# A change to a kernel

A Trainium2 kernel in Tile for eight cores. Each change is traced through the code before it is run; then its result is given, and at the end why.

## The inputs

From the reference program:

~~~python
D_MODEL = 1024
BATCH = 1
SEQ = 1024
DEPTH = 1
ATTN_HEADS = 8
HEAD_DIM = 64
KV_GROUPS = 2
HEADS_PER_GROUP = ATTN_HEADS // KV_GROUPS
ATTN_DIM = ATTN_HEADS * HEAD_DIM
KV_DIM = KV_GROUPS * HEAD_DIM
N_NSA_BRANCHES = 3
CMP_BLOCK = 32
CMP_STRIDE = 16
CMP_HIDDEN = 2 * HEAD_DIM
SLC_BLOCK = 64
N_SELECT = 16
WINDOW = 512
Q_BLOCK = 64
FORCE_BONUS = 1000.0
RWKV_HEADS = 8
RWKV_HEAD_DIM = 64
RWKV_DIM = RWKV_HEADS * RWKV_HEAD_DIM
W_LORA = 64
A_LORA = 64
G_LORA = 128
RWKV_MIX_DIM = 3 * RWKV_DIM + W_LORA + A_LORA + G_LORA
N_BRANCHES = 2
D_FF = 4 * D_MODEL
NSA_DIM = ATTN_DIM + 6 * KV_DIM + N_NSA_BRANCHES * ATTN_HEADS
PROJ_DIM = NSA_DIM + RWKV_MIX_DIM + N_BRANCHES * D_MODEL
RMS_EPS = 1e-6
GN_EPS = 64e-5
NEG_INF = -1e30
kernel_name = "nsa_rwkv7_gated_hybrid"
~~~

The reference program's inputs, by name, type and shape, before any split over the cores:

~~~text
x: bfloat16 [1, 1024, 1024]
mix_norm: bfloat16 [1, 1024]
w_in: bfloat16 [1, 1024, 5144]
q_gain: bfloat16 [1, 64]
k_gain: bfloat16 [1, 3, 64]
cmp_pos: bfloat16 [1, 2, 32, 64]
cmp_w1: bfloat16 [1, 2, 2048, 128]
cmp_w2: bfloat16 [1, 2, 128, 64]
w_attn_branch: bfloat16 [1, 512, 1024]
tok_mix: bfloat16 [1, 1792]
w0: bfloat16 [1, 512]
w_lora_up: bfloat16 [1, 64, 512]
a0: bfloat16 [1, 512]
a_lora_up: bfloat16 [1, 64, 512]
g_lora_up: bfloat16 [1, 128, 512]
k_k: bfloat16 [1, 512]
k_a: bfloat16 [1, 512]
r_k: bfloat16 [1, 8, 64]
ln_x_w: bfloat16 [1, 512]
ln_x_b: bfloat16 [1, 512]
w_rwkv_branch: bfloat16 [1, 512, 1024]
w_out: bfloat16 [1, 1024, 1024]
ffn_norm: bfloat16 [1, 1024]
w_ffn_up: bfloat16 [1, 1024, 4096]
w_ffn_down: bfloat16 [1, 4096, 1024]
~~~

## The kernel

This version passes the check below. Parts that the changes do not touch are left out, as marked.

~~~python
import contextlib
import math
import ml_dtypes
import numpy as np
import concourse.bass as bass
from concourse import mybir
ALL = ("core_a", "core_b", "hbm")
F32 = mybir.dt.float32
BF16 = mybir.dt.bfloat16
F16 = mybir.dt.float16
ACT = mybir.ActivationFunctionType
ALU = mybir.AluOpType
AX = mybir.AxisListType
GROUP = [list(range(8))]
NEG = -1.0e30
DECAY = math.exp(-0.5)
SMALL_M = -1.0e7
def input_shard_spec():
    return {
        "x": (None, ALL, None),
        "w_lora_up": (None, None, ALL),
        "a_lora_up": (None, None, ALL),
# ... lines 23 to 30 left out
    }
def _constants():
    i = np.arange(128)
    t, s = np.meshgrid(i, i)
# ... lines 35 to 72 left out
def kernel(tc, ins, outs):
    nc = tc.nc
    out = outs[0]
    PE, V, A, G, SY = nc.tensor, nc.vector, nc.scalar, nc.gpsimd, nc.sync
    def mm(o, l, r, start=True, stop=True):
        PE.matmul(o, lhsT=l, rhs=r, start=start, stop=stop, skip_group_check=True)
    pid = nc.partition_id()
# ... lines 80 to 82 left out
    with st:
        cp = st.enter_context(tc.tile_pool(name="cp", bufs=1))
        bg = st.enter_context(tc.tile_pool(name="bg", bufs=5))
        ps2 = st.enter_context(tc.tile_pool(name="ps2", bufs=2, space=bass.MemoryType.PSUM))
        ps1 = st.enter_context(tc.tile_pool(name="ps1", bufs=3, space=bass.MemoryType.PSUM))
        pso = st.enter_context(tc.tile_pool(name="pso", bufs=1, space=bass.MemoryType.PSUM))
        wks = contextlib.ExitStack()
        wk = wks.enter_context(tc.tile_pool(name="wk", bufs=1))
        lnexp = []
        def PO(shape, dt=F32):
            return pso.tile(shape, dt, tag="po", name="po")
        def act0(inst):
            for e in lnexp:
                tc.add_manual_dep(inst.ins, e.ins.name,
                                  mybir.DependencyInfo(mybir.DependencyClass.NoSync, mybir.DependencyReason.DATA),
                                  reason="one table load")
            return inst
        def P1(shape, dt=F32):
            return ps1.tile(shape, dt, tag="p1", name="p1")
        def P2(shape, dt=F32):
            return ps2.tile(shape, dt, tag="p2", name="p2")
        def T(name, shape, dt, pool=None):
            return (pool or cp).tile(shape, dt, name=name)
# ... lines 106 to 109 left out
        pL = phL.enter_context(tc.tile_pool(name="phL", bufs=1, side="right"))
        p1p = ph1.enter_context(tc.tile_pool(name="ph1", bufs=1))
        xo = T("xo", [128, 1024], BF16)
        SY.dma_start(out=xo[:], in_=ins["x"][0])
        mnb = T("mnb", [128, 8], BF16)
        A.dma_start(out=mnb[:], in_=ins["mix_norm"][0].rearrange("(k p) -> p k", p=128))
        cst = T("cst", [128, cdata.shape[1]], BF16)
        A.dma_start(out=cst[:, 0:256], in_=ctab[:, 0:256])
        lw = T("lw", [128, 64], BF16)
        A.dma_start(out=lw[0:64, :], in_=ins["w_lora_up"][0])
        A.dma_start(out=lw[64:128, :], in_=ins["a_lora_up"][0])
        lg = T("lg", [128, 64], BF16)
        A.dma_start(out=lg[:], in_=ins["g_lora_up"][0])
        def C(k):
            o, n = coff[k]
            return cst[:, o:o + n]
        mkt = T("mkt", [1, 8], F32)
        marks = []
        SYNC = mybir.DependencyInfo(mybir.DependencyClass.Sync, mybir.DependencyReason.DATA)
        def mark():
            trig = [i for i in nc.cur_bb.bb.instructions if "HostgenTrigger" in type(i).__name__ or "HostgenTrigger" in str(i)][-1]
            with tc.issue_after(trig):
                m = G.memset(mkt[:, len(marks):len(marks) + 1], 0.0)
            marks.append(m)
        def hold(dma):
            tc.add_manual_dep(dma.ins, marks[-1].ins.name, SYNC, reason="after the exchange")
        wv = w_in.rearrange("(kt p) c -> p kt c", p=128)
        wL = p1p.tile([128, 8, 256], BF16, name="wL", tag="wL")
# ... lines 138 to 141 left out
        SY.dma_start(out=wR[:, :, 192:256], in_=wv[:, :, bass.ds(pid * 64, 64)])
        def col(ap):
            return ap.rearrange("(p o) -> p o", o=1)
        lo64 = slice(0, 64)
        NV = 40
        vb = T("vb", [128, NV], BF16)
        vf = T("vf", [128, NV], F32)
# ... lines 149 to 160 left out
        epst = T("epst", [128, 4], F32)
        V.memset(epst[:, 0:1], 1e-6)
        V.memset(epst[:, 1:2], -0.5)
        V.memset(epst[:, 2:3], 8.0 * math.log(2.0))
        V.tensor_copy(out=mnf[:], in_=mnb[:])
        mu = ins["tok_mix"][0]
        lo64 = slice(0, 64)
        ld = G.dma_start
        ld(out=vb[lo64, 16:19], in_=mu[0:1536].rearrange("(j c) -> c j", c=512)[bass.ds(pid * 64, 64), :])
# ... lines 170 to 172 left out
        ld(out=vb[lo64, 28:29], in_=col(ins["r_k"][0].flatten()))
        def vec(j, r=slice(0, 128)):
            return vf[r, j:j + 1]
        def rsqrt(o, i):
            G.tensor_tensor(out=o, in0=i, in1=epst[0:i.shape[0], 1:2].to_broadcast(list(i.shape)), op=ALU.pow)
        identh = T("identh", [128, 128], F16)
        V.tensor_copy(out=identh[:], in_=C("ident"))
        onesh = T("onesh", [128, 128], F16)
        V.tensor_copy(out=onesh[:], in_=C("blockones"))
        ssq = T("ssq", [128, 2], F32)
        scr = p1p.tile([128, 1024], BF16, name="scr", tag="scr")
        A.activation(scr[:], xo[:], ACT.Square, accum_out=ssq[:, 0:1])
        V.tensor_scalar(out=ssq[:, 0:1], in0=ssq[:, 0:1], scalar1=1.0 / 1024, scalar2=1e-6, op0=ALU.mult, op1=ALU.add)
        rsqrt(ssq[:, 1:2], ssq[:, 0:1])
        dg = T("dg", [128, 128], F16, p1p)
        V.tensor_scalar(out=dg[:], in0=C("ident"), scalar1=ssq[:, 1:2], scalar2=None, op0=ALU.mult)
        uo = [T("uo%d" % h, [128, 4, 128], F16, p1p) for h in range(2)]
        wKV = T("wKV", [128, 8, 768], BF16, p1p)
        sqk_ = T("sqk_", [128, 256], F16, p1p)
        rsk = T("rsk", [128, 256], F32, p1p)
        gk = T("gk", [128, 2, 3, 128], F16, p1p)
        lo_ = T("lo_", [128, 2, 128], F16, p1p)
        kvR = T("kvR", [128, 8, 2, 3, 128], F16, pL)
        w1 = T("w1", [128, 32, 128], BF16, pL)
        wG = T("wG", [128, 8, 260], BF16, p1p)
        uT = [T("uT%d" % h, [128, 8, 4, 128], F16, p1p) for h in range(2)]
        for h in range(2):
# ... lines 200 to 202 left out
            V.tensor_tensor(out=uo[h][:], in0=pt[:], in1=mnf[:, 4 * h:4 * h + 4].unsqueeze(2).to_broadcast([128, 4, 128]), op=ALU.mult)
            with tc.collective(replica_groups=GROUP, shared_outs=[uT[h][:]], sems=1, stream="u%d" % h) as cc:
                (rv,) = cc.sems
                cc.remote_dma_broadcast_einops(uT[h][:], uo[h][:], remote_sem=rv, repeat="R p k t -> S p R k t")
                cc.wait_inc(rv, 16, acquire=[uT[h][:]])
        mark()
        V.tensor_copy(out=vb[64:128, 16:19], in_=vb[0:64, 16:19])
        V.tensor_copy(out=vb[64:128, 24:29], in_=vb[0:64, 24:29])
        V.tensor_copy(out=vb[64:128, 22:24], in_=vb[0:64, 22:24])
        V.tensor_copy(out=vf[:, 16:21], in_=vb[:, 16:21])
        V.tensor_copy(out=vf[:, 24:29], in_=vb[:, 24:29])
        V.tensor_copy(out=vf[:, 22:24], in_=vb[:, 22:24])
        V.tensor_copy(out=vf[:, 8:16], in_=vb[:, 8:16])
        V.tensor_scalar(out=vf[:, 29:34], in0=vb[:, 16:21], scalar1=-1.0, scalar2=1.0, op0=ALU.mult, op1=ALU.add)
        V.tensor_scalar(out=vf[:, 34:36], in0=vb[:, 24:26], scalar1=0.5, scalar2=None, op0=ALU.mult)
        V.tensor_scalar(out=vf[:, 36:37], in0=vb[:, 27:28], scalar1=0.5, scalar2=None, op0=ALU.mult)
        V.tensor_scalar(out=vf[:, 37:38], in0=vb[:, 27:28], scalar1=-0.5, scalar2=1.0, op0=ALU.mult, op1=ALU.add)
        V.tensor_scalar(out=vf[64:128, 38:39], in0=vb[64:128, 21:22], scalar1=0.125, scalar2=None, op0=ALU.mult)
# ... lines 221 to 226 left out
        lor = T("lor", [128, 2, 1026], F16, p1p)
        G.memset(lor[:, :, 0:2], 0.0)
        pl = P1([128, 2, 128])
        for j in range(2):
            for kt in range(8):
                mm(pl[:, j, :], wL[:, kt, 128 * j:128 * j + 128], uo[kt // 4][:, kt % 4, :], kt == 0, kt == 7)
        A.activation(lo_[:], pl[:], ACT.Copy)
        lview = lor[:, :, 2:1026].rearrange("p j (r t) -> p j r t", t=128)
        with tc.collective(replica_groups=GROUP, shared_outs=[lview], sems=1, stream="l") as cc:
            (rv,) = cc.sems
            cc.remote_dma_broadcast_einops(lview, lo_[:], remote_sem=rv, repeat="R p j t -> S p j R t")
            cc.wait_inc(rv, 16, acquire=[lview])
        def proj(c0):
            p = P2([128, 1024])
            for kh in range(2):
                for h in range(2):
                    for kt in range(4 * kh, 4 * kh + 4):
                        mm(p[:, 512 * h:512 * h + 512], wR[:, kt, c0:c0 + 128],
                           uT[kh][:, 4 * h:4 * h + 4, kt % 4, :], kt == 0, kt == 7)
            return p
# ... lines 247 to 250 left out
        for j, nm in ((1, "k"), (0, "r")):
            for h in range(2):
                A.activation(psh[nm][64 * h:64 * h + 64, 2:514], p[64 * j:64 * j + 64, 512 * h:512 * h + 512], ACT.Copy)
        q3 = [T("q%d" % b, [66, 1024], F16) for b in range(3)]
        p = proj(128)
        for h in range(2):
            A.activation(psh["v"][64 * h:64 * h + 64, 2:514], p[0:64, 512 * h:512 * h + 512], ACT.Copy)
        rq = slice(64, 128)
        sq = p1p.tile([128, 1024], F16, name="sqq", tag="scr")
        A.activation(sq[rq, :], p[rq, :], ACT.Square, scale=0.125)
        rs_t = p1p.tile([128, 1024], F32, name="rs_t", tag="wL")
# ... lines 262 to 266 left out
        V.scalar_tensor_tensor(out=q3[0][0:64, :], in0=p[rq, :], scalar=vec(38, rq),
                               in1=rs_t[rq, :], op0=ALU.mult, op1=ALU.mult)
# ... lines 269 to 276 left out
        for kt in range(8):
# ... lines 278 to 292 left out
        with tc.collective(replica_groups=GROUP, shared_outs=[kvR[:]], sems=1, stream="k") as cc:
            (rv,) = cc.sems
            cc.remote_dma_broadcast_einops(kvR[:], gk[:], remote_sem=rv, repeat="R p g a t -> S p R g a t")
            cc.wait_inc(rv, 16, acquire=[kvR[:]])
        mark()
        tail = False
        def wload(src, pool=None):
            t_ = (pool or bg).tile([128, 8, 1024], BF16, tag="big", name="big")
            d_ = SY.dma_start(out=t_[:], in_=src)
            if pool is None and not tail:
                hold(d_)
            return t_
        kt8 = lambda ap: ap.rearrange("(kt p) c -> p kt c", p=128)
        wab = bg.tile([128, 8, 1024], BF16, tag="big", name="big")
        hold(SY.dma_start(out=wab[:, 0:4, :], in_=kt8(ins["w_attn_branch"][0])))
        hold(SY.dma_start(out=wab[:, 4:8, :], in_=kt8(ins["w_rwkv_branch"][0])))
        wo = wload(kt8(ins["w_out"][0]))
        up_src = lambda j: kt8(ins["w_ffn_up"][0])[:, :, 1024 * j:1024 * j + 1024]
        dn_src = lambda j: kt8(ins["w_ffn_down"][0][1024 * j:1024 * j + 1024, :])
        wup = [wload(up_src(j)) for j in range(3)]
        ksT = T("ksT", [66, 1024], F16)
        kwT = T("kwT", [66, 1024], F16)
        kcT = T("kcT", [66, 64], F16)
# ... lines 316 to 318 left out
        for t_ in (ksT, kwT, kcT):
            G.memset(t_[64:66, :], 256.0)
        G.memset(kcT[0:64, :], 0.0)
        gv = nc.vector.partition_id() // 4
        own = lambda r, a_: kvR[r, :, bass.ds(gv, 1), a_, :].squeeze(2)
        t8 = lambda ap: ap.rearrange("p (r t) -> p r t", t=128)
        rkv_sel = []
        rkv_sel.append(lambda: V.tensor_copy(out=t8(kv[:]), in_=own(slice(0, 128), 1)))
# ... lines 327 to 329 left out
        mix = {}
# ... lines 331 to 343 left out
        V.tensor_scalar(out=rn[:], in0=pk[:], scalar1=1e-24, scalar2=None, op0=ALU.max)
# ... lines 345 to 347 left out
        for j in range(2):
# ... lines 349 to 351 left out
            lm.append(m)
        act0(A.activation(lm[0][0:64, :], lm[0][0:64, :], ACT.Tanh))
        act0(A.activation(lm[1][:], lm[1][:], ACT.Tanh, scale=0.5))
        V.tensor_scalar(out=lm[1][:], in0=lm[1][:], scalar1=0.5, scalar2=0.5, op0=ALU.mult, op1=ALU.add)
        sgs = T("sgs", [128, 8, 260], F16, p1p)
        gts = T("gts", [128, 8, 3], F32)
        for i in range(8):
            pt = P2([128, 260])
            for kt in range(8):
                mm(pt[:, 0:259], uT[kt // 4][:, i, kt % 4, :], wG[:, kt, 0:259], kt == 0, kt == 7)
            act0(A.activation(sgs[:, i, 0:259], pt[:, 0:259], ACT.Tanh, scale=0.5))
        V.tensor_scalar(out=sgs[:, :, 0:259], in0=sgs[:, :, 0:259], scalar1=0.5, scalar2=0.5, op0=ALU.mult, op1=ALU.add)
        V.tensor_copy(out=gts[:], in_=sgs[:, :, 256:259])
        sg = T("sg", [128, 8, 2, 128], F16)
        with tc.collective(replica_groups=GROUP, shared_outs=[sg[:]], sems=1, stream="g") as cc:
            (rv,) = cc.sems
            cc.remote_dma_broadcast_einops(sg[:], sgs[:, :, 0:256].rearrange("p i (b c) -> p i b c", b=2), remote_sem=rv,
                                           rearrange="R p S b c -> S p R b c")
            cc.wait_inc(rv, 16, acquire=[sg[:]])
        ph1.close()
        ph2 = contextlib.ExitStack()
        rk = ph2.enter_context(tc.tile_pool(name="rk", bufs=1, reuse_waits="tile"))
        pha = contextlib.ExitStack()
        ident = C("ident")
        def R(name, shape, dt):
            return rk.tile(shape, dt, name=name)
        rec = [T("rec%d" % b, [128, 8, 64], BF16) for b in range(2)]
        def a2a(dst, src, stream):
            with tc.collective(replica_groups=GROUP, shared_outs=[dst[:]], sems=1, stream=stream) as cc:
                (rv,) = cc.sems
                inc = cc.remote_dma_broadcast_einops(dst[:], src[:], remote_sem=rv, rearrange="R p S f -> S p R f")
                cc.wait_inc(rv, 16, acquire=[dst[:]])
        sgf = lambda b, ns: sg[:, ns.start // 128:ns.stop // 128, b, :]
        def branch(b, dst, pool):
            pt = pool([128, 4, 128], BF16)
            rv = rec[b][:].rearrange("p a b -> p (a b)")
            for k in range(4):
                PE.transpose(pt[:, k, :], rv[:, 128 * k:128 * k + 128], ident)
            yT = T("yT%d" % b, [128, 4, 128], BF16)
            V.tensor_copy(out=yT[:], in_=pt[:])
            for n in range(2):
                ns = slice(512 * n, 512 * n + 512)
                p = pool([128, 512])
                for k in range(4):
                    mm(p[:], yT[:, k, :], wab[:, 4 * b + k, ns], k == 0, k == 3)
                V.tensor_tensor(out=dst[:, ns].rearrange("p (r c) -> p r c", c=128),
                                in0=p[:].rearrange("p (r c) -> p r c", c=128), in1=sgf(b, ns), op=ALU.mult)
        gT = R("gT", [128, 8, 64], F32)
        pg = P1([128, 8, 64])
        for i in range(8):
            mm(pg[:, i, :], lm[1][:, i * 128:(i + 1) * 128], lg[:])
        A.activation(gT[:], pg[:], ACT.Copy)
        za, aa = R("zw", [128, 512], F32), R("za", [128, 512], F32)
        for j, dst in enumerate((za, aa)):
            pz = P1([128, 512])
            r = slice(64 * j, 64 * j + 64)
            for h in range(2):
                mm(pz[64 * h:64 * h + 64, :], lw[r, :], lm[0][r, 512 * h:512 * h + 512])
            A.activation(dst[:], pz[:], ACT.Tanh, scale=0.5, bias=vec(34 + j))
        ldc = za
        V.tensor_scalar(out=ldc[:], in0=za[:], scalar1=-0.5 * DECAY, scalar2=-0.5 * DECAY, op0=ALU.mult, op1=ALU.add)
        cm = R("cm", [128, 4, 128], F32)
        G.memset(cm[:], 1.0)
        G.memset(cm[:, :, 0:1], 0.0)
        L = rk.tile([128, 4, 128], F32, name="L", tag="t2")
        f2 = lambda t: t[:].rearrange("p a b -> p (a b)")
        V.tensor_tensor_scan(out=f2(L), data0=f2(cm), data1=ldc[:], initial=0.0, op0=ALU.mult, op1=ALU.add)
        lmid = R("lmid", [128, 4, 1], F32)
        V.tensor_copy(out=lmid[:], in_=L[:, :, 63:64])
        V.tensor_tensor(out=L[:], in0=L[:], in1=lmid[:].to_broadcast([128, 4, 128]), op=ALU.subtract)
        Lp = R("Lp", [128, 512], F32)
        V.tensor_tensor(out=Lp[:], in0=f2(L), in1=ldc[:], op=ALU.subtract)
        Ep, En, Em = rk.tile([128, 512], F32, name="Ep", tag="t0"), rk.tile([128, 512], F32, name="En", tag="t1"), Lp
        A.activation(Ep[:], f2(L), ACT.Exp)
        A.activation(En[:], f2(L), ACT.Exp, scale=-1.0)
        A.activation(Em[:], Lp[:], ACT.Exp)
        fc = R("fc", [128, 4], F32)
        lm2 = R("lm2", [128, 4], F32)
        G.memset(lm2[:], 0.0)
        V.tensor_copy(out=lm2[:, 0:3], in_=lmid[:, 1:4, 0])
        V.tensor_copy(out=lm2[0:64, 3:4], in_=lmid[64:128, 0, :])
        V.tensor_tensor(out=fc[:], in0=lm2[:], in1=L[:, :, 127], op=ALU.add)
        anc_a = A.activation(fc[:], fc[:], ACT.Exp)
        kk = rn
        V.scalar_tensor_tensor(out=kk[:], in0=mix["k"][:], scalar=vec(26), in1=rn[:], op0=ALU.mult, op1=ALU.mult)
        AR = R("AR", [128, 4, 2, 128], BF16)
        v3 = lambda t: t[:].rearrange("p (a b) -> p a b", a=4)
        V.scalar_tensor_tensor(out=AR[:, :, 0, :], in0=v3(kk), scalar=-1.0, in1=v3(Em), op0=ALU.mult, op1=ALU.mult)
        V.tensor_tensor(out=AR[:, :, 1, :], in0=v3(mix["r"]), in1=v3(Ep), op=ALU.mult)
        km = R("km", [128, 512], F32)
        V.tensor_scalar(out=km[:], in0=aa[:], scalar1=vec(36), scalar2=vec(37), op0=ALU.mult, op1=ALU.add)
        V.tensor_tensor(out=km[:], in0=km[:], in1=mix["k"][:], op=ALU.mult)
        sa = aa
        V.tensor_scalar(out=sa[:], in0=aa[:], scalar1=0.5, scalar2=0.5, op0=ALU.mult, op1=ALU.add)
        V.tensor_tensor(out=sa[:], in0=sa[:], in1=kk[:], op=ALU.mult)
        Bt = R("Bt", [128, 4, 128], BF16)
        V.tensor_tensor(out=f2(Bt), in0=sa[:], in1=En[:], op=ALU.mult)
        Kt = R("Kt", [128, 4, 128], BF16)
        V.tensor_tensor(out=f2(Kt), in0=km[:], in1=En[:], op=ALU.mult)
        rkb = R("rkb", [128, 4, 128], BF16)
        anc_v = V.scalar_tensor_tensor(out=f2(rkb), in0=km[:], scalar=vec(28), in1=mix["r"][:], op0=ALU.mult, op1=ALU.mult)
        vb16 = R("vb16", [128, 512], BF16)
        G.tensor_copy(out=vb16[:], in_=mix["v"][:])
        TM = {}
        for nm, src in (("K", lambda j: Kt[:, j, :]), ("B", lambda j: Bt[:, j, :]),
# ... lines 457 to 468 left out
        AAV = TM["AAV"]
# ... lines 470 to 473 left out
        V.tensor_copy(out=bon[:].rearrange("p h j -> p j h"), in_=pb[:].rearrange("p (j h) -> p j h", h=2))
        amask = C("amask").rearrange("p (a b) -> p a b", a=2)
        AM = R("AM", [128, 8, 4, 128], BF16)
# ... lines 477 to 487 left out
        X = rk.tile([128, 8, 128], F16, name="X")
        XT = rk.tile([128, 8, 128], F16, name="XT")
# ... lines 490 to 498 left out
        for l in range(1, 7):
            b = 1 << l
            Y1 = rk.tile([128, 8, 128], F16, name="Y1", tag="Y1", bufs=2)
# ... lines 502 to 528 left out
        V.tensor_copy(out=AAV[:, :, 1, :], in_=p[:])
        GH = R("GH", [128, 8, 2, 64], BF16)
# ... lines 531 to 543 left out
        PT = R("PT", [128, 4, 64], BF16)
        V.tensor_tensor(out=PT[:], in0=pP[:], in1=C("eye64").unsqueeze(1).to_broadcast([128, 4, 64]), op=ALU.add)
        fQ = R("fQ", [128, 4, 64], F32)
        V.tensor_tensor(out=fQ[:], in0=pQ[:], in1=fc[:].unsqueeze(2).to_broadcast([128, 4, 64]), op=ALU.mult)
        RG = R("RG", [128, 4, 128], BF16)
        V.tensor_tensor(out=RG[:], in0=pR[:], in1=AR[:, :, 1, :], op=ALU.add)
        Z = R("Z", [128, 4, 64], BF16)
# ... lines 551 to 566 left out
        G.tensor_tensor(out=wg[:], in0=gT[:], in1=row8(1), op=ALU.mult)
        bv = rk.tile([128, 8, 64], F32, name="bv", tag="t2")
        G.tensor_tensor(out=bv[:], in0=TM["V"][:], in1=bc(bon[:].rearrange("p h j -> p (h j)")), op=ALU.mult)
        G.tensor_tensor(out=bv[:], in0=bv[:], in1=row8(2), op=ALU.add)
        G.tensor_tensor(out=bv[:], in0=bv[:], in1=gT[:], op=ALU.mult)
        mean = R("mean", [128, 8], F32)
        yc = rk.tile([128, 8, 64], F32, name="yc", tag="t0")
# ... lines 574 to 586 left out
        ysq = rk.tile([128, 8, 64], F32, name="ysq", tag="t1")
        A.activation(ysq[:], yc[:], ACT.Square)
        var = R("var", [128, 8], F32)
        V.tensor_reduce(out=var[:], in_=ysq[:], axis=AX.X, op=ALU.add)
        V.tensor_scalar(out=var[:], in0=var[:], scalar1=1.0 / 64, scalar2=64e-5, op0=ALU.mult, op1=ALU.add)
        rsqrt(var[:], var[:])
        V.tensor_tensor(out=yc[:], in0=yc[:], in1=wg[:], op=ALU.mult)
        V.tensor_tensor(out=yc[:], in0=yc[:], in1=bc(var[:]), op=ALU.mult)
        ybb = R("ybb", [128, 8, 64], BF16)
        V.tensor_tensor(out=ybb[:], in0=yc[:], in1=bv[:], op=ALU.add)
# ... lines 597 to 647 left out
        at = pha.enter_context(tc.tile_pool(name="at", bufs=1, side="right", reuse_waits="tile"))
        mx = T("mx", [128, 3, 8], F32)
        q0 = q3[0]
        for i in range(8):
            qi = q0[0:64, i * 128:(i + 1) * 128]
            w = (i + 1) * 128
            p = P2([128, 1024])
            for n in range(0, w, 512):
                e = min(n + 512, w)
                mm(p[:, n:e], qi, ksT[0:64, n:e])
            mm(p[:, i * 128:w], ident, C("diag_qk"), False, True)
            V.tensor_reduce(out=mx[:, 1, i:i + 1], in_=p[:, 0:w], axis=AX.X, op=ALU.max)
            lo = max(0, i - 4)
            n0 = (i + 1 - lo)
            p = P2([128, 1024])
            for a0 in range(0, n0, 4):
                a1 = min(a0 + 4, n0)
                mm(p[:, a0 * 128:a1 * 128], qi, kwT[0:64, (lo + a0) * 128:(lo + a1) * 128])
            mm(p[:, (n0 - 1) * 128:n0 * 128], ident, C("diag_qk"), False, True)
            if i >= 4:
                mm(p[:, 0:128], ident, C("edge_qk"), False, True)
            V.tensor_reduce(out=mx[:, 2, i:i + 1], in_=p[:, 0:n0 * 128], axis=AX.X, op=ALU.max)
        p = PO([128, 8, 64])
        mm(p[:].rearrange("p a b -> p (a b)"), ident, C("cmp_qk"), True, False)
        for i in range(8):
            mm(p[:, i, :], q0[0:64, i * 128:(i + 1) * 128], kcT[0:64, :], False, i == 7)
        V.tensor_reduce(out=mx[:, 0, :], in_=p[:], axis=AX.X, op=ALU.max)
        V.tensor_scalar(out=mx[:], in0=mx[:], scalar1=SMALL_M, scalar2=-1.0 / 256, op0=ALU.max, op1=ALU.mult)
        m2 = T("m2", [128, 3, 8, 2], F16, at)
        V.tensor_copy(out=m2[:, :, :, 0], in_=mx[:])
        V.tensor_tensor(out=m2[:, :, :, 1], in0=mx[:], in1=m2[:, :, :, 0], op=ALU.subtract)
        for b in range(3):
            p = P2([128, 1024])
            for i in range(8):
                mm(p[64:66, i * 128:(i + 1) * 128], m2[:, b, i, :], identh[:])
            if b == 1:
                V.tensor_copy(out=q3[b][64:66, :], in_=p[64:66, :])
            else:
                A.activation(q3[b][64:66, :], p[64:66, :], ACT.Copy)
        ya = T("ya", [128, 8, 64], F32, at)
        yab = T("yab", [128, 8, 64], BF16)
        scl = T("scl", [128, 8], F32)
        for b in (0, 1, 2):
            pts = []
            if b == 0:
                p = P2([128, 1024])
                for n in range(2):
                    mm(p[0:64, 512 * n:512 * n + 512], kcT[:], q3[0][:, 512 * n:512 * n + 512])
                for i in range(8):
                    mm(p[0:64, 128 * i:128 * i + 128], C("cmp_qk")[:, 64 * i:64 * i + 64], ident, False, True)
                pt = at.tile([128, 1024], F16, name="ptc")
                A.activation(pt[0:63, :], p[0:63, :], ACT.Exp)
                pts.append((pt, 0))
            else:
                kT = ksT if b == 1 else kwT
                for j in range(8):
# ... lines 704 to 712 left out
                    pt = at.tile([128, (8 - j) * 128], F16, name="pt%d" % j, tag="pt%d" % j)
                    A.activation(pt[:, 0:w], p[:, 0:w], ACT.Exp)
                    pts.append((pt, j))
            for g in range(2):
# ... lines 717 to 727 left out
                sc = at.tile([128, 4, 1], F32, name="sc", tag="sc", bufs=4)
                V.tensor_scalar(out=sc[:], in0=po[:, :, 64:65], scalar1=1e-30, scalar2=None, op0=ALU.max)
                V.reciprocal(out=sc[:], in_=sc[:])
                V.tensor_tensor(out=sc[:], in0=sc[:], in1=gts[:, gs, b:b + 1], op=ALU.mult)
                scb = sc[:].to_broadcast([128, 4, 64])
                if b == 0:
                    V.tensor_tensor(out=ya[:, gs, :], in0=po[:, :, 0:64], in1=scb, op=ALU.mult)
                else:
                    tmp = at.tile([128, 4, 64], F32, name="tmp", tag="tmp", bufs=2)
                    V.tensor_tensor(out=tmp[:], in0=po[:, :, 0:64], in1=scb, op=ALU.mult)
                    dst = yab if b == 2 else ya
                    G.tensor_tensor(out=dst[:, gs, :], in0=ya[:, gs, :], in1=tmp[:], op=ALU.add)
        a2a(rec[0], yab, "a")
        mga = T("mga", [128, 1024], F16)
        branch(0, mga, PO)
# ... lines 743 to 745 left out
        dn = st.enter_context(tc.tile_pool(name="dn", bufs=2, reuse_waits="tile"))
        tl = st.enter_context(tc.tile_pool(name="tl", bufs=1, reuse_waits="tile"))
# ... lines 748 to 751 left out
        def TL(name, shape, dt):
            return tl.tile(shape, dt, name=name)
        mgb = TL("mgb", [128, 1024], F32)
        branch(1, mgb, P1)
        mb = TL("mb", [128, 1024], BF16)
        for n in range(2):
            ns = slice(512 * n, 512 * n + 512)
            V.tensor_tensor(out=mb[:, ns], in0=mga[:, ns], in1=mgb[:, ns], op=ALU.add)
        mT = TL("mT", [128, 8, 128], BF16)
        for g in range(2):
            pt = P1([128, 4, 128], BF16)
            for k in range(4):
                PE.transpose(pt[:, k, :], mb[:, 512 * g + 128 * k:512 * g + 128 * k + 128], ident)
            A.activation(mT[:, 4 * g:4 * g + 4], pt[:], ACT.Copy)
        x1 = TL("x1", [128, 1024], F32)
        p = P2([128, 1024])
        hs = TL("hs", [128, 4], F32)
        for n in range(2):
            ns = slice(512 * n, 512 * n + 512)
            for k in range(8):
                mm(p[:, ns], mT[:, k, :], wo[:, k, ns], k == 0, k == 7)
            V.tensor_tensor(out=x1[:, ns], in0=p[:, ns], in1=xo[:, ns], op=ALU.add)
            A.activation(mgb[:, ns], x1[:, ns], ACT.Square, accum_out=hs[:, n:n + 1])
        V.tensor_tensor(out=hs[:, 2:3], in0=hs[:, 0:1], in1=hs[:, 1:2], op=ALU.add)
        V.tensor_scalar(out=hs[:, 2:3], in0=hs[:, 2:3], scalar1=1.0 / 1024, scalar2=1e-6, op0=ALU.mult, op1=ALU.add)
        rsqrt(hs[:, 3:4], hs[:, 2:3])
        hb_ = TL("hb_", [128, 1024], BF16)
        hT = TL("hT", [128, 8, 128], BF16)
        for g in range(2):
            ns = slice(512 * g, 512 * g + 512)
            V.tensor_scalar(out=hb_[:, ns], in0=x1[:, ns], scalar1=hs[:, 3:4], scalar2=None, op0=ALU.mult)
            pt = P1([128, 4, 128], BF16)
            for k in range(4):
                PE.transpose(pt[:, k, :], hb_[:, 512 * g + 128 * k:512 * g + 128 * k + 128], ident)
            V.tensor_tensor(out=hT[:, 4 * g:4 * g + 4], in0=pt[:],
                            in1=vf[:, 8 + 4 * g:12 + 4 * g].unsqueeze(2).to_broadcast([128, 4, 128]), op=ALU.mult)
        act = TL("act", [128, 32, 128], BF16)
        for f4 in range(8):
            p = P1([128, 4, 128])
            for f in range(4):
                ff = 4 * f4 + f
# ... lines 793 to 796 left out
            rl = tl.tile([128, 4, 128], F32, name="rl", tag="rl", bufs=2)
            A.activation(rl[:], p[:], ACT.Relu)
            V.tensor_tensor(out=act[:, 4 * f4:4 * f4 + 4], in0=rl[:], in1=rl[:], op=ALU.mult)
        for n in range(4):
            ns = slice(256 * n, 256 * n + 256)
            ev = TL("ev%d" % n, [128, 8, 256], BF16)
            fo = TL("fo%d" % n, [128, 256], BF16)
            p = P1([128, 256])
            for k in range(32):
                mm(p[:], act[:, k, :], wdn[k // 8][:, k % 8, ns], k == 0, k == 31)
            V.tensor_tensor(out=fo[:], in0=p[:], in1=x1[:, ns], op=ALU.add)
            with tc.collective(replica_groups=GROUP, shared_outs=[ev[:]], sems=1, stream="f%d" % n) as cc:
                (rv,) = cc.sems
                cc.remote_dma_broadcast_einops(ev[:], fo[:], remote_sem=rv, repeat="R p f -> S p R f")
                cc.wait_inc(rv, 16, acquire=[ev[:]])
            SY.dma_start(out=out[0].rearrange("(r p) c -> p r c", p=128)[:, :, ns], in_=ev[:])
~~~

## The check

Each version is built for the chip and then run in the instruction-level simulator with its race detector on. The run must end, and the outputs must be finite and agree with the reference within bounds. A version can fail by a data race, a semaphore race, a deadlock, NaN or inf, wrong values, a read of memory that it has not written, or a refusal by the build. The simulator fills memory that was never written with NaN and refuses most reads of bytes that still belong to an earlier tile. Tile gives a tile its slot at its first write; tiles of one tag take their slots in the order in which the code first writes them, while other ready work may be reordered; a deadlock over slots is found when the kernel is built. The race detector takes semaphore waits and drains, with what follows from them, as order. Queue order serves between TensorE's matmuls and transposes, except in the row-tile case below; on another engine it does not order a compute instruction's write after an earlier compute instruction's read, whatever the distance. It also counts as data races, when nothing orders them, two engines on one PSUM bank and 32-partition quadrant, reads included; two matmuls from different row tiles of one tiling mode into one bank and quadrant; and two Pool instructions in which different Q7 cores both read or both write the same 16 partitions, the cores being counted from each operand's start partition. A wait on an engine's compute instruction covers its earlier compute instructions. Most reads of SBUF or PSUM bytes last written under another tensor's name are refused, padding included.

## Change 1, to the kernel above

~~~diff
--- before.py
+++ after.py
@@ -163,6 +163,16 @@
         V.memset(epst[:, 1:2], -0.5)
         V.memset(epst[:, 2:3], 8.0 * math.log(2.0))
         V.tensor_copy(out=mnf[:], in_=mnb[:])
+        q3 = [T("q%d" % b, [128, 1024], F16) for b in range(3)]
+        ksT = T("ksT", [128, 1024], F16)
+        kwT = T("kwT", [128, 1024], F16)
+        kcT = T("kcT", [128, 64], F16)
+        hi64 = slice(64, 128)
+        for t_ in (ksT, kwT, *q3):
+            V.memset(t_[hi64, :], 0.0)
+        V.memset(kcT[:], 0.0)
+        for t_ in (ksT, kwT, kcT):
+            V.memset(t_[64:66, :], 256.0)
         mu = ins["tok_mix"][0]
         lo64 = slice(0, 64)
         ld = G.dma_start
@@ -182,8 +192,8 @@
         ssq = T("ssq", [128, 2], F32)
         scr = p1p.tile([128, 1024], BF16, name="scr", tag="scr")
         A.activation(scr[:], xo[:], ACT.Square, accum_out=ssq[:, 0:1])
-        V.tensor_scalar(out=ssq[:, 0:1], in0=ssq[:, 0:1], scalar1=1.0 / 1024, scalar2=1e-6, op0=ALU.mult, op1=ALU.add)
-        rsqrt(ssq[:, 1:2], ssq[:, 0:1])
+        A.activation(ssq[:, 1:2], ssq[:, 0:1], ACT.Ln, scale=1.0 / 1024, bias=epst[:, 0:1])
+        A.activation(ssq[:, 1:2], ssq[:, 1:2], ACT.Exp, scale=-0.5)
         dg = T("dg", [128, 128], F16, p1p)
         V.tensor_scalar(out=dg[:], in0=C("ident"), scalar1=ssq[:, 1:2], scalar2=None, op0=ALU.mult)
         uo = [T("uo%d" % h, [128, 4, 128], F16, p1p) for h in range(2)]
@@ -205,6 +215,18 @@
                 (rv,) = cc.sems
                 cc.remote_dma_broadcast_einops(uT[h][:], uo[h][:], remote_sem=rv, repeat="R p k t -> S p R k t")
                 cc.wait_inc(rv, 16, acquire=[uT[h][:]])
+        lor = T("lor", [128, 2, 1026], F16, p1p)
+        G.memset(lor[:, :, 0:2], 0.0)
+        pl = P1([128, 2, 128])
+        for j in range(2):
+            for kt in range(8):
+                mm(pl[:, j, :], wL[:, kt, 128 * j:128 * j + 128], uo[kt // 4][:, kt % 4, :], kt == 0, kt == 7)
+        A.activation(lo_[:], pl[:], ACT.Copy)
+        lview = lor[:, :, 2:1026].rearrange("p j (r t) -> p j r t", t=128)
+        with tc.collective(replica_groups=GROUP, shared_outs=[lview], sems=1, stream="l") as cc:
+            (rv,) = cc.sems
+            cc.remote_dma_broadcast_einops(lview, lo_[:], remote_sem=rv, repeat="R p j t -> S p j R t")
+            cc.wait_inc(rv, 16, acquire=[lview])
         mark()
         V.tensor_copy(out=vb[64:128, 16:19], in_=vb[0:64, 16:19])
         V.tensor_copy(out=vb[64:128, 24:29], in_=vb[0:64, 24:29])
@@ -224,18 +246,9 @@
         hold(SY.dma_start(out=cst[:, 256:], in_=ctab[:, 256:]))
         for c in range(2):
             hold(SY.dma_start(out=w1[64 * c:64 * c + 64], in_=ins["cmp_w1"][0, c].rearrange("(j d) h -> d j h", d=64)))
-        lor = T("lor", [128, 2, 1026], F16, p1p)
-        G.memset(lor[:, :, 0:2], 0.0)
-        pl = P1([128, 2, 128])
-        for j in range(2):
-            for kt in range(8):
-                mm(pl[:, j, :], wL[:, kt, 128 * j:128 * j + 128], uo[kt // 4][:, kt % 4, :], kt == 0, kt == 7)
-        A.activation(lo_[:], pl[:], ACT.Copy)
-        lview = lor[:, :, 2:1026].rearrange("p j (r t) -> p j r t", t=128)
-        with tc.collective(replica_groups=GROUP, shared_outs=[lview], sems=1, stream="l") as cc:
-            (rv,) = cc.sems
-            cc.remote_dma_broadcast_einops(lview, lo_[:], remote_sem=rv, repeat="R p j t -> S p j R t")
-            cc.wait_inc(rv, 16, acquire=[lview])
+        pw = P1([128, 512])
+        for _ in range(13):
+            mm(pw[:], onesh[:], q3[0][:, 0:512])
         def proj(c0):
             p = P2([128, 1024])
             for kh in range(2):
@@ -251,7 +264,6 @@
         for j, nm in ((1, "k"), (0, "r")):
             for h in range(2):
                 A.activation(psh[nm][64 * h:64 * h + 64, 2:514], p[64 * j:64 * j + 64, 512 * h:512 * h + 512], ACT.Copy)
-        q3 = [T("q%d" % b, [66, 1024], F16) for b in range(3)]
         p = proj(128)
         for h in range(2):
             A.activation(psh["v"][64 * h:64 * h + 64, 2:514], p[0:64, 512 * h:512 * h + 512], ACT.Copy)
@@ -310,15 +322,9 @@
         up_src = lambda j: kt8(ins["w_ffn_up"][0])[:, :, 1024 * j:1024 * j + 1024]
         dn_src = lambda j: kt8(ins["w_ffn_down"][0][1024 * j:1024 * j + 1024, :])
         wup = [wload(up_src(j)) for j in range(3)]
-        ksT = T("ksT", [66, 1024], F16)
-        kwT = T("kwT", [66, 1024], F16)
-        kcT = T("kcT", [66, 64], F16)
         vt = T("vt", [128, 8, 2, 65], F16)
         kv = T("kv", [128, 1024], F16, wk)
         G.memset(vt[:, :, :, 64:65], 1.0)
-        for t_ in (ksT, kwT, kcT):
-            G.memset(t_[64:66, :], 256.0)
-        G.memset(kcT[0:64, :], 0.0)
         gv = nc.vector.partition_id() // 4
         own = lambda r, a_: kvR[r, :, bass.ds(gv, 1), a_, :].squeeze(2)
         t8 = lambda ap: ap.rearrange("p (r t) -> p r t", t=128)
@@ -353,20 +359,25 @@
         act0(A.activation(lm[0][0:64, :], lm[0][0:64, :], ACT.Tanh))
         act0(A.activation(lm[1][:], lm[1][:], ACT.Tanh, scale=0.5))
         V.tensor_scalar(out=lm[1][:], in0=lm[1][:], scalar1=0.5, scalar2=0.5, op0=ALU.mult, op1=ALU.add)
-        sgs = T("sgs", [128, 8, 260], F16, p1p)
         gts = T("gts", [128, 8, 3], F32)
+        sgs = T("sgs", [128, 8, 2, 128], F16, p1p)
+        for b in range(2):
+            p = P2([128, 1024])
+            for h in range(2):
+                for kt in range(8):
+                    mm(p[:, 512 * h:512 * h + 512], wG[:, kt, 128 * b:128 * b + 128], uT[kt // 4][:, 4 * h:4 * h + 4, kt % 4, :], kt == 0, kt == 7)
+            act0(A.activation(sgs[:, :, b, :], p[:].rearrange("p (i t) -> p i t", t=128), ACT.Tanh, scale=0.5))
+        pt = PO([128, 8, 3])
         for i in range(8):
-            pt = P2([128, 260])
             for kt in range(8):
-                mm(pt[:, 0:259], uT[kt // 4][:, i, kt % 4, :], wG[:, kt, 0:259], kt == 0, kt == 7)
-            act0(A.activation(sgs[:, i, 0:259], pt[:, 0:259], ACT.Tanh, scale=0.5))
-        V.tensor_scalar(out=sgs[:, :, 0:259], in0=sgs[:, :, 0:259], scalar1=0.5, scalar2=0.5, op0=ALU.mult, op1=ALU.add)
-        V.tensor_copy(out=gts[:], in_=sgs[:, :, 256:259])
+                mm(pt[:, i, :], uT[kt // 4][:, i, kt % 4, :], wG[:, kt, 256:259], kt == 0, kt == 7)
+        act0(A.activation(gts[:], pt[:], ACT.Tanh, scale=0.5))
+        V.tensor_scalar(out=gts[:], in0=gts[:], scalar1=0.5, scalar2=0.5, op0=ALU.mult, op1=ALU.add)
+        V.tensor_scalar(out=sgs[:], in0=sgs[:], scalar1=0.5, scalar2=0.5, op0=ALU.mult, op1=ALU.add)
         sg = T("sg", [128, 8, 2, 128], F16)
         with tc.collective(replica_groups=GROUP, shared_outs=[sg[:]], sems=1, stream="g") as cc:
             (rv,) = cc.sems
-            cc.remote_dma_broadcast_einops(sg[:], sgs[:, :, 0:256].rearrange("p i (b c) -> p i b c", b=2), remote_sem=rv,
-                                           rearrange="R p S b c -> S p R b c")
+            cc.remote_dma_broadcast_einops(sg[:], sgs[:], remote_sem=rv, rearrange="R p S b t -> S p R b t")
             cc.wait_inc(rv, 16, acquire=[sg[:]])
         ph1.close()
         ph2 = contextlib.ExitStack()
@@ -381,8 +392,7 @@
                 (rv,) = cc.sems
                 inc = cc.remote_dma_broadcast_einops(dst[:], src[:], remote_sem=rv, rearrange="R p S f -> S p R f")
                 cc.wait_inc(rv, 16, acquire=[dst[:]])
-        sgf = lambda b, ns: sg[:, ns.start // 128:ns.stop // 128, b, :]
-        def branch(b, dst, pool):
+        def branch(b, pool):
             pt = pool([128, 4, 128], BF16)
             rv = rec[b][:].rearrange("p a b -> p (a b)")
             for k in range(4):
@@ -390,12 +400,16 @@
             yT = T("yT%d" % b, [128, 4, 128], BF16)
             V.tensor_copy(out=yT[:], in_=pt[:])
             for n in range(2):
-                ns = slice(512 * n, 512 * n + 512)
-                p = pool([128, 512])
-                for k in range(4):
-                    mm(p[:], yT[:, k, :], wab[:, 4 * b + k, ns], k == 0, k == 3)
-                V.tensor_tensor(out=dst[:, ns].rearrange("p (r c) -> p r c", c=128),
-                                in0=p[:].rearrange("p (r c) -> p r c", c=128), in1=sgf(b, ns), op=ALU.mult)
+                p = pool([128, 4, 128])
+                for m in range(4):
+                    for k in range(4):
+                        mm(p[:, m, :], wab[:, 4 * b + k, 512 * n + 128 * m:512 * n + 128 * m + 128], yT[:, k, :], k == 0, k == 3)
+                ms = slice(4 * n, 4 * n + 4)
+                if b == 0:
+                    V.tensor_tensor(out=mga[:, ms, :], in0=p[:], in1=sg[:, ms, 0, :], op=ALU.mult)
+                else:
+                    V.tensor_tensor(out=mgb[:, ms, :], in0=p[:], in1=sg[:, ms, 1, :], op=ALU.mult)
+                    V.tensor_tensor(out=mT[:, ms, :], in0=mgb[:, ms, :], in1=mga[:, ms, :], op=ALU.add)
         gT = R("gT", [128, 8, 64], F32)
         pg = P1([128, 8, 64])
         for i in range(8):
@@ -408,48 +422,48 @@
             for h in range(2):
                 mm(pz[64 * h:64 * h + 64, :], lw[r, :], lm[0][r, 512 * h:512 * h + 512])
             A.activation(dst[:], pz[:], ACT.Tanh, scale=0.5, bias=vec(34 + j))
-        ldc = za
-        V.tensor_scalar(out=ldc[:], in0=za[:], scalar1=-0.5 * DECAY, scalar2=-0.5 * DECAY, op0=ALU.mult, op1=ALU.add)
-        cm = R("cm", [128, 4, 128], F32)
+        ldc = rk.tile([128, 4, 129], F32, name="ldc", tag="t1")
+        G.memset(ldc[:, :, 0:1], 0.0)
+        v3 = lambda t: t[:].rearrange("p (a b) -> p a b", a=4)
+        f2 = lambda t: t[:].rearrange("p a b -> p (a b)")
+        V.tensor_scalar(out=ldc[:, :, 1:129], in0=v3(za), scalar1=-0.5 * DECAY, scalar2=-0.5 * DECAY, op0=ALU.mult, op1=ALU.add)
+        cm = R("cm", [128, 4, 129], F32)
         G.memset(cm[:], 1.0)
         G.memset(cm[:, :, 0:1], 0.0)
-        L = rk.tile([128, 4, 128], F32, name="L", tag="t2")
-        f2 = lambda t: t[:].rearrange("p a b -> p (a b)")
-        V.tensor_tensor_scan(out=f2(L), data0=f2(cm), data1=ldc[:], initial=0.0, op0=ALU.mult, op1=ALU.add)
+        L = rk.tile([128, 4, 129], F32, name="L", tag="t2")
+        V.tensor_tensor_scan(out=f2(L), data0=f2(cm), data1=f2(ldc), initial=0.0, op0=ALU.mult, op1=ALU.add)
         lmid = R("lmid", [128, 4, 1], F32)
-        V.tensor_copy(out=lmid[:], in_=L[:, :, 63:64])
-        V.tensor_tensor(out=L[:], in0=L[:], in1=lmid[:].to_broadcast([128, 4, 128]), op=ALU.subtract)
-        Lp = R("Lp", [128, 512], F32)
-        V.tensor_tensor(out=Lp[:], in0=f2(L), in1=ldc[:], op=ALU.subtract)
-        Ep, En, Em = rk.tile([128, 512], F32, name="Ep", tag="t0"), rk.tile([128, 512], F32, name="En", tag="t1"), Lp
-        A.activation(Ep[:], f2(L), ACT.Exp)
-        A.activation(En[:], f2(L), ACT.Exp, scale=-1.0)
-        A.activation(Em[:], Lp[:], ACT.Exp)
+        V.tensor_copy(out=lmid[:], in_=L[:, :, 64:65])
+        V.tensor_tensor(out=L[:], in0=L[:], in1=lmid[:].to_broadcast([128, 4, 129]), op=ALU.subtract)
+        Ep, En = rk.tile([128, 4, 129], F32, name="Ep", tag="t0"), rk.tile([128, 4, 128], F32, name="En", tag="t1")
+        A.activation(Ep[:], L[:], ACT.Exp)
+        A.activation(En[:], L[:, :, 1:129], ACT.Exp, scale=-1.0)
         fc = R("fc", [128, 4], F32)
         lm2 = R("lm2", [128, 4], F32)
         G.memset(lm2[:], 0.0)
         V.tensor_copy(out=lm2[:, 0:3], in_=lmid[:, 1:4, 0])
         V.tensor_copy(out=lm2[0:64, 3:4], in_=lmid[64:128, 0, :])
-        V.tensor_tensor(out=fc[:], in0=lm2[:], in1=L[:, :, 127], op=ALU.add)
+        V.tensor_tensor(out=fc[:], in0=lm2[:], in1=L[:, :, 128], op=ALU.add)
         anc_a = A.activation(fc[:], fc[:], ACT.Exp)
         kk = rn
         V.scalar_tensor_tensor(out=kk[:], in0=mix["k"][:], scalar=vec(26), in1=rn[:], op0=ALU.mult, op1=ALU.mult)
+        km = R("km", [128, 512], F32)
+        sa = R("sa", [128, 512], F32)
+        A.activation(sa[:], aa[:], ACT.Copy, scale=0.5, bias=0.5)
+        A.activation(km[:], aa[:], ACT.Identity, scale=vec(36), bias=vec(37))
         AR = R("AR", [128, 4, 2, 128], BF16)
-        v3 = lambda t: t[:].rearrange("p (a b) -> p a b", a=4)
-        V.scalar_tensor_tensor(out=AR[:, :, 0, :], in0=v3(kk), scalar=-1.0, in1=v3(Em), op0=ALU.mult, op1=ALU.mult)
-        V.tensor_tensor(out=AR[:, :, 1, :], in0=v3(mix["r"]), in1=v3(Ep), op=ALU.mult)
-        km = R("km", [128, 512], F32)
-        V.tensor_scalar(out=km[:], in0=aa[:], scalar1=vec(36), scalar2=vec(37), op0=ALU.mult, op1=ALU.add)
-        V.tensor_tensor(out=km[:], in0=km[:], in1=mix["k"][:], op=ALU.mult)
-        sa = aa
-        V.tensor_scalar(out=sa[:], in0=aa[:], scalar1=0.5, scalar2=0.5, op0=ALU.mult, op1=ALU.add)
         V.tensor_tensor(out=sa[:], in0=sa[:], in1=kk[:], op=ALU.mult)
+        G.tensor_tensor(out=km[:], in0=km[:], in1=mix["k"][:], op=ALU.mult)
+        V.scalar_tensor_tensor(out=AR[:, :, 0, :], in0=v3(kk), scalar=-1.0, in1=Ep[:, :, 0:128], op0=ALU.mult, op1=ALU.mult)
         Bt = R("Bt", [128, 4, 128], BF16)
-        V.tensor_tensor(out=f2(Bt), in0=sa[:], in1=En[:], op=ALU.mult)
+        V.tensor_tensor(out=Bt[:], in0=v3(sa), in1=En[:], op=ALU.mult)
+        V.tensor_tensor(out=AR[:, :, 1, :], in0=v3(mix["r"]), in1=Ep[:, :, 1:129], op=ALU.mult)
         Kt = R("Kt", [128, 4, 128], BF16)
-        V.tensor_tensor(out=f2(Kt), in0=km[:], in1=En[:], op=ALU.mult)
+        anc_v = V.tensor_tensor(out=Kt[:], in0=v3(km), in1=En[:], op=ALU.mult)
+        rr = R("rr", [128, 512], F32)
         rkb = R("rkb", [128, 4, 128], BF16)
-        anc_v = V.scalar_tensor_tensor(out=f2(rkb), in0=km[:], scalar=vec(28), in1=mix["r"][:], op0=ALU.mult, op1=ALU.mult)
+        G.tensor_scalar(out=rr[:], in0=mix["r"][:], scalar1=vec(28), scalar2=None, op0=ALU.mult)
+        G.tensor_tensor(out=f2(rkb), in0=km[:], in1=rr[:], op=ALU.mult)
         vb16 = R("vb16", [128, 512], BF16)
         G.tensor_copy(out=vb16[:], in_=mix["v"][:])
         TM = {}
@@ -647,47 +661,49 @@
         phL.close()
         at = pha.enter_context(tc.tile_pool(name="at", bufs=1, side="right", reuse_waits="tile"))
         mx = T("mx", [128, 3, 8], F32)
+        m2 = T("m2", [128, 3, 8, 2], F16, at)
         q0 = q3[0]
+        def finish_max(b):
+            V.tensor_scalar(out=mx[:, b, :], in0=mx[:, b, :], scalar1=SMALL_M, scalar2=-1.0 / 256, op0=ALU.max, op1=ALU.mult)
+            V.tensor_copy(out=m2[:, b, :, 0], in_=mx[:, b, :])
+            V.tensor_tensor(out=m2[:, b, :, 1], in0=mx[:, b, :], in1=m2[:, b, :, 0], op=ALU.subtract)
+            p = P2([128, 1024])
+            for i in range(8):
+                mm(p[64:66, i * 128:(i + 1) * 128], m2[:, b, i, :], identh[:])
+            A.activation(q3[b][64:66, :], p[64:66, :], ACT.Copy)
         for i in range(8):
-            qi = q0[0:64, i * 128:(i + 1) * 128]
+            qi = q0[:, i * 128:(i + 1) * 128]
             w = (i + 1) * 128
             p = P2([128, 1024])
             for n in range(0, w, 512):
                 e = min(n + 512, w)
-                mm(p[:, n:e], qi, ksT[0:64, n:e])
+                mm(p[:, n:e], qi, ksT[:, n:e])
             mm(p[:, i * 128:w], ident, C("diag_qk"), False, True)
             V.tensor_reduce(out=mx[:, 1, i:i + 1], in_=p[:, 0:w], axis=AX.X, op=ALU.max)
+        finish_max(1)
+        for i in range(8):
+            qi = q0[:, i * 128:(i + 1) * 128]
             lo = max(0, i - 4)
             n0 = (i + 1 - lo)
             p = P2([128, 1024])
             for a0 in range(0, n0, 4):
                 a1 = min(a0 + 4, n0)
-                mm(p[:, a0 * 128:a1 * 128], qi, kwT[0:64, (lo + a0) * 128:(lo + a1) * 128])
+                mm(p[:, a0 * 128:a1 * 128], qi, kwT[:, (lo + a0) * 128:(lo + a1) * 128])
             mm(p[:, (n0 - 1) * 128:n0 * 128], ident, C("diag_qk"), False, True)
             if i >= 4:
                 mm(p[:, 0:128], ident, C("edge_qk"), False, True)
             V.tensor_reduce(out=mx[:, 2, i:i + 1], in_=p[:, 0:n0 * 128], axis=AX.X, op=ALU.max)
+        finish_max(2)
         p = PO([128, 8, 64])
         mm(p[:].rearrange("p a b -> p (a b)"), ident, C("cmp_qk"), True, False)
         for i in range(8):
-            mm(p[:, i, :], q0[0:64, i * 128:(i + 1) * 128], kcT[0:64, :], False, i == 7)
+            mm(p[:, i, :], q0[:, i * 128:(i + 1) * 128], kcT[:], False, i == 7)
         V.tensor_reduce(out=mx[:, 0, :], in_=p[:], axis=AX.X, op=ALU.max)
-        V.tensor_scalar(out=mx[:], in0=mx[:], scalar1=SMALL_M, scalar2=-1.0 / 256, op0=ALU.max, op1=ALU.mult)
-        m2 = T("m2", [128, 3, 8, 2], F16, at)
-        V.tensor_copy(out=m2[:, :, :, 0], in_=mx[:])
-        V.tensor_tensor(out=m2[:, :, :, 1], in0=mx[:], in1=m2[:, :, :, 0], op=ALU.subtract)
-        for b in range(3):
-            p = P2([128, 1024])
-            for i in range(8):
-                mm(p[64:66, i * 128:(i + 1) * 128], m2[:, b, i, :], identh[:])
-            if b == 1:
-                V.tensor_copy(out=q3[b][64:66, :], in_=p[64:66, :])
-            else:
-                A.activation(q3[b][64:66, :], p[64:66, :], ACT.Copy)
+        finish_max(0)
         ya = T("ya", [128, 8, 64], F32, at)
         yab = T("yab", [128, 8, 64], BF16)
         scl = T("scl", [128, 8], F32)
-        for b in (0, 1, 2):
+        for b in (1, 2, 0):
             pts = []
             if b == 0:
                 p = P2([128, 1024])
@@ -730,16 +746,16 @@
                 V.reciprocal(out=sc[:], in_=sc[:])
                 V.tensor_tensor(out=sc[:], in0=sc[:], in1=gts[:, gs, b:b + 1], op=ALU.mult)
                 scb = sc[:].to_broadcast([128, 4, 64])
-                if b == 0:
+                if b == 1:
                     V.tensor_tensor(out=ya[:, gs, :], in0=po[:, :, 0:64], in1=scb, op=ALU.mult)
                 else:
                     tmp = at.tile([128, 4, 64], F32, name="tmp", tag="tmp", bufs=2)
                     V.tensor_tensor(out=tmp[:], in0=po[:, :, 0:64], in1=scb, op=ALU.mult)
-                    dst = yab if b == 2 else ya
+                    dst = yab if b == 0 else ya
                     G.tensor_tensor(out=dst[:, gs, :], in0=ya[:, gs, :], in1=tmp[:], op=ALU.add)
         a2a(rec[0], yab, "a")
-        mga = T("mga", [128, 1024], F16)
-        branch(0, mga, PO)
+        mga = T("mga", [128, 8, 128], F32)
+        branch(0, PO)
         pha.close()
         ph2.close()
         wks.close()
@@ -751,40 +767,32 @@
         wdn += [wload(dn_src(j)) for j in range(1, 4)]
         def TL(name, shape, dt):
             return tl.tile(shape, dt, name=name)
-        mgb = TL("mgb", [128, 1024], F32)
-        branch(1, mgb, P1)
-        mb = TL("mb", [128, 1024], BF16)
-        for n in range(2):
-            ns = slice(512 * n, 512 * n + 512)
-            V.tensor_tensor(out=mb[:, ns], in0=mga[:, ns], in1=mgb[:, ns], op=ALU.add)
+        mgb = TL("mgb", [128, 8, 128], F32)
         mT = TL("mT", [128, 8, 128], BF16)
-        for g in range(2):
-            pt = P1([128, 4, 128], BF16)
-            for k in range(4):
-                PE.transpose(pt[:, k, :], mb[:, 512 * g + 128 * k:512 * g + 128 * k + 128], ident)
-            A.activation(mT[:, 4 * g:4 * g + 4], pt[:], ACT.Copy)
+        branch(1, P1)
         x1 = TL("x1", [128, 1024], F32)
+        x1b = TL("x1b", [128, 1024], BF16)
+        hT = TL("hT", [128, 8, 128], BF16)
         p = P2([128, 1024])
         hs = TL("hs", [128, 4], F32)
+        junk2 = TL("junk2", [128, 512], BF16)
         for n in range(2):
             ns = slice(512 * n, 512 * n + 512)
             for k in range(8):
                 mm(p[:, ns], mT[:, k, :], wo[:, k, ns], k == 0, k == 7)
+            V.tensor_tensor(out=x1b[:, ns], in0=p[:, ns], in1=xo[:, ns], op=ALU.add)
+            pt = P1([128, 4, 128], BF16)
+            for k in range(4):
+                PE.transpose(pt[:, k, :], x1b[:, 512 * n + 128 * k:512 * n + 128 * k + 128], ident)
+            V.tensor_tensor(out=hT[:, 4 * n:4 * n + 4], in0=pt[:],
+                            in1=vf[:, 8 + 4 * n:12 + 4 * n].unsqueeze(2).to_broadcast([128, 4, 128]), op=ALU.mult)
+        for n in range(2):
+            ns = slice(512 * n, 512 * n + 512)
             V.tensor_tensor(out=x1[:, ns], in0=p[:, ns], in1=xo[:, ns], op=ALU.add)
-            A.activation(mgb[:, ns], x1[:, ns], ACT.Square, accum_out=hs[:, n:n + 1])
+            A.activation(junk2[:], x1[:, ns], ACT.Square, accum_out=hs[:, n:n + 1])
         V.tensor_tensor(out=hs[:, 2:3], in0=hs[:, 0:1], in1=hs[:, 1:2], op=ALU.add)
         V.tensor_scalar(out=hs[:, 2:3], in0=hs[:, 2:3], scalar1=1.0 / 1024, scalar2=1e-6, op0=ALU.mult, op1=ALU.add)
-        rsqrt(hs[:, 3:4], hs[:, 2:3])
-        hb_ = TL("hb_", [128, 1024], BF16)
-        hT = TL("hT", [128, 8, 128], BF16)
-        for g in range(2):
-            ns = slice(512 * g, 512 * g + 512)
-            V.tensor_scalar(out=hb_[:, ns], in0=x1[:, ns], scalar1=hs[:, 3:4], scalar2=None, op0=ALU.mult)
-            pt = P1([128, 4, 128], BF16)
-            for k in range(4):
-                PE.transpose(pt[:, k, :], hb_[:, 512 * g + 128 * k:512 * g + 128 * k + 128], ident)
-            V.tensor_tensor(out=hT[:, 4 * g:4 * g + 4], in0=pt[:],
-                            in1=vf[:, 8 + 4 * g:12 + 4 * g].unsqueeze(2).to_broadcast([128, 4, 128]), op=ALU.mult)
+        V.reciprocal(out=hs[:, 3:4], in_=hs[:, 2:3])
         act = TL("act", [128, 32, 128], BF16)
         for f4 in range(8):
             p = P1([128, 4, 128])
@@ -804,7 +812,7 @@
             p = P1([128, 256])
             for k in range(32):
                 mm(p[:], act[:, k, :], wdn[k // 8][:, k % 8, ns], k == 0, k == 31)
-            V.tensor_tensor(out=fo[:], in0=p[:], in1=x1[:, ns], op=ALU.add)
+            V.scalar_tensor_tensor(out=fo[:], in0=p[:], scalar=hs[:, 3:4], in1=x1[:, ns], op0=ALU.mult, op1=ALU.add)
             with tc.collective(replica_groups=GROUP, shared_outs=[ev[:]], sems=1, stream="f%d" % n) as cc:
                 (rv,) = cc.sems
                 cc.remote_dma_broadcast_einops(ev[:], fo[:], remote_sem=rv, repeat="R p f -> S p R f")
~~~

### Trace

1. The hunks in order:
- Setup: `q3`, `ksT`, `kwT`, `kcT` become 128-row tiles in `cp`, made early; Vector memsets cover rows 64-127, and all of `kcT`.
- RMS scale: the multiply-add and `rsqrt` become Ln and Exp on Scalar over `ssq`.
- The `lor`/`pl`/"l" exchange moves ahead of the first `mark()`.
- In the place it left, 13 matmuls go into `pw`, a P1 tile.
- The old tile makers and the Pool memsets go.
- Gates: `sgs` turns to [channel, token block, branch, token]; `gts` comes from a PO tile.
- `branch` computes transposed outputs, writing `mga`, `mgb`, `mT`.
- RWKV: 129-column `ldc`, `cm`, `L`, `Ep` on tags t0, t1, t2; new `sa`, `rr`.
- Attention: 128-row contractions, `finish_max`, branch order 1, 2, 0.
- Tail: `x1b` is transposed unnormalised, `junk2` is new, and `hs[:, 3:4]` scales the output.

2. Setup bytes. `for t_ in (ksT, kwT, *q3): V.memset(t_[hi64, :], 0.0)` writes partitions 64-127 of five tiles. `V.memset(kcT[:], 0.0)` writes all of `kcT`. Then rows 64:66 of the three key tiles become 256. The overlapping Vector writes are tracked by Tile. Rows 0-63 of `ksT`, `kwT` and `q3` remain unwritten at this point. Free-dimension bytes per tile are as before (2 KiB), so added partitions cost no space.

3. RMS scale. Ln of ssq/1024 + 1e-6 followed by Exp at -0.5 gives the power -0.5. The bias `epst[:, 0:1]` is set by `V.memset(epst[:, 0:1], 1e-6)`. The in-place Exp depends on Ln through the tile, so Tile orders it.

4. Moved exchange "l". Its inputs are `wL`, `uo` and `lo_`, all made above the new place. `mark()` picks the last trigger, now the one of "l", so the held loads start later; no data depends on that. This closes.

5. The 13 matmuls: `mm(pw[:], onesh[:], q3[0][:, 0:512])`. The moving operand is partitions 0-127, columns 0-511 of `q3[0]`; `onesh` is [128, 128], so K is 128. Is every byte written before trip 1? Rows 64-127 have the memset of step 2. Rows 0-63 get their printed write at `V.scalar_tensor_tensor(out=q3[0][0:64, :], in0=p[rq, :], ...)`, which follows `p = proj(128)`, further down the code than these matmuls.

6. Can a left-out line write rows 0-63 earlier? Before the change, the name `q3` was bound only after the first `proj` result had been used, at the removed line `q3 = [T("q%d" % b, [66, 1024], F16) ...]`. Unchanged left-out lines above that place therefore could not use it, and the diff adds no other writer. So no line above the matmuls writes those bytes.

7. Can scheduling place the later write first? Tile tracks dependences in traced order: the read comes first, so the later write becomes write-after-read and waits for the matmuls. All 13 trips (0, 6 and 12 alike) read rows 0-63, 64 × 512 fp16 values, unwritten. `q3[0]` is a singly made tile in a bufs=1 pool, so no earlier version supplies data under its name.

8. Does the unused result excuse it? `pw` is never read, and each trip has start true, so by the Trainium skill's PSUM page the bits are cleared and the data overwritten; a later P1 user with start true overwrites too. NaN in `pw` would hardly reach an output. The check, however, names a read of memory that the version has not written as a failure in itself, and the read is by the PE from SBUF. The fault stands.

9. Gates. `sgs[:, :, b, :]` receives p viewed as 8 × 128 tokens, partition = channel. Sending S and receiving R gives `sg[p, R, b, t]`: channel block R for the own tokens, which matches `p[:, m, :]` in `branch`. `gts` has 8 groups of 3 columns in one bank, run one after another; each start clears bits, not finished data. Correct.

10. `branch`: for n=0, m=0..3 the output is channel blocks 0-3 with `wab` as the stationary operand; for n=1, blocks 4-7. The sum goes to `mT`, which is already the transposed form the `wo` matmuls need. `mga`, `mgb` and `mT` are bound before their calls. The values agree.

11. RWKV scan. Column 0 of `ldc` is 0 and of `cm` is 0, so `L[:, :, 0]` is 0 and column t+1 holds the old column t. `lmid` takes 64 in place of 63, `fc` 128 in place of 127. `Ep[:, :, 0:128]` equals the former `Em`. Tag t1 passes from `ldc` to `En`: the last read of `ldc` is the scan, and `En` needs `L`, so there is no cycle. The Pool products of `km`, `rr` and `rkb` span the same 128 partitions, so each core reads its own rows.

12. Attention maxima. `q0` rows 64:66 are zero until `finish_max(0)`, called after every maximum that uses `q0`; 256 × 0 adds nothing. Rows 66-127 are zero on both sides. By then rows 0-63 have been written. In the branch loop, 1 starts `ya` and 0 ends in `yab`, as `dst` says. Closed.

13. Tail. Relu squared of s·h is s² times relu squared of h, and the reciprocal of the mean square plus epsilon is s². Each half of p is its own PSUM bank: 512 fp32 is 2 KiB. `junk2` is rewritten on Scalar under Tile's tracking. The only PSUM input of the final instruction is p. Nothing fails here.

14. Ranking: steps 5 to 8 give one fault that holds on every schedule, early in the run; nothing found later competes. Since `pw` is consumed by nothing, NaN in an output is a less apt description than the unwritten read. The forecast is a refusal at the first of the 13 matmuls, on `q3[0]` partitions 0-63.

Verdict before the run: it reads memory that it has not written, or goes out of bounds (chance of passing: 6 in 100).

### Result

The version read memory that it had not written, or went out of bounds.

~~~text
concourse.bass_interp.WorkerFailure: Worker process crashed during simulation: 1 (exit code 1), 2 (exit code 1), 3 (exit code 1), 4 (exit code 1), 5 (exit code 1), 6 (exit code 1), 7 (exit code 1), 8 (exit code 1)
Worker 1 raised RuntimeError: Attempt to read data for sbuf tensor q0_164 (id: 21) accessed memory that's partially uninitialized
(The other workers' errors are in this exception's `raised`, and on stderr.)
~~~

## Trying a fix

Steps 5 to 8 found it: `q0_164` is `q3[0]`, named by `T("q%d" % b, ...)`, and "partially" fits rows 64-127 set, rows 0-63 not. A repair can write columns 0-511 of those rows first; a memset keeps the 13 full-height matmuls unchanged.

~~~diff
--- before.py
+++ after.py
@@ -171,4 +171,5 @@
         for t_ in (ksT, kwT, *q3):
             V.memset(t_[hi64, :], 0.0)
+        V.memset(q3[0][0:64, 0:512], 0.0)
         V.memset(kcT[:], 0.0)
         for t_ in (ksT, kwT, kcT):
~~~

All 128 partitions of columns 0-511 are then written before the matmuls read them, and Tile orders the memset, the reads and the later `q3[0][0:64, :]` write. No tile or byte is added. The later write replaces every zero, so values stay. The remaining risk is a second fault in the attention, RWKV or tail hunks, which the early refusal hid; their recount shows none. Chance of passing: 83 in 100.

The patched version passed the check.

The run confirms that the added memset closes the unwritten read and that no second fault of this check lay behind it; the patched version was not run on a chip. The patch cures the fault: the matmuls now read defined zeros. It keeps the whole change and costs one more Vector memset of 64 × 512 values in the setup. Widening the setup memset of `q3[0]` to all rows would serve as well.

## Why change 1 failed

The rule that decides the case comes from the check as stated: a matmul's read of memory that the version has not written fails, whether or not the product is used. Before the change these lines were protected because no matmul read `q3[0]` ahead of its values: the tile was made only after the first `proj`, and rows 0-63 were written before the attention matmuls took them.

On a chip (not run) no output would likely suffer: `pw` is read by nothing, each matmul has start true, and by the Trainium skill's PSUM page a later matmul with `first_mm` clears the bits and overwrites. Only the checker objects.

The trace in hindsight. The forecast was right. Step 5 decided it, by asking who had written rows 0-63 before the first of the 13 matmuls; step 6 closed the left-out lines through the late binding of `q3` in the passing kernel, and step 7 the schedule. Two side remarks are wrong, and the verdict rests on neither: step 2 gives every tile 2 KiB per partition, but `kcT` has 64 fp16 columns, 128 bytes; and step 1 puts `cm` on tags t0 to t2, but `R("cm", ...)` passes none of these tags. The result settles that an unused product does not excuse the read, the doubt of step 8. It confirms no later step by itself; the patched version, which differs in one added memset, shows that the hunks of steps 9 to 13 hid no failure of this check. No second fault was named.

To carry over. When a read is added ahead of a tile's usual writer, as these filler matmuls are, list which partitions and columns have been written by that place in the code; a memset of one half does not cover an operand that spans all 128.
